# A change to a kernel

A Trainium2 kernel in Tile. Each change is traced through the code before it is run; then its result is given, and at the end why.

## The inputs

From the reference program:

~~~python
D_MODEL = 1024
BATCH = 1
SEQ = 512
DEPTH = 2
CHUNK = 64
D_PLE = 256
N_EVEN = (DEPTH + 1) // 2
N_ODD = DEPTH // 2
D_FF = 2816
A_HEADS = 8
A_KV_HEADS = 2
A_GROUP = A_HEADS // A_KV_HEADS
A_HEAD_DIM = 64
A_WIDTH = A_HEADS * A_HEAD_DIM
A_KV_WIDTH = A_KV_HEADS * A_HEAD_DIM
A_WINDOW = 128
A_PREV_CHUNKS = A_WINDOW // CHUNK
B_WIDTH = 512
B_BLOCKS = 8
B_BLOCK = B_WIDTH // B_BLOCKS
B_CONV = 4
RG_C = 8.0
AB_PROJ = A_WIDTH + 2 * A_KV_WIDTH + 2 * B_WIDTH
C_HEADS = 8
C_HEAD_DIM = 128
C_WIDTH = C_HEADS * C_HEAD_DIM
C_CONV = 4
C_PROJ = 4 * C_WIDTH + 2 * C_HEADS
DN_ALPHA = (2.0 * DEPTH) ** 0.25
DN_BETA = (8.0 * DEPTH) ** -0.25
LN_EPS = 1e-5
NORM_EPS = 1e-6
NEG = -1e30
kernel_name = 'hybrid_swa_rglru_gdn_deepnorm_macaron'
~~~

The reference program's inputs, by name, type and shape:

~~~text
x: float32 [1, 512, 1024]
p: float32 [2, 1, 512, 256]
ffn1_wg: float32 [2, 1024, 2816]
ffn1_wu: float32 [2, 1024, 2816]
ffn1_wd: float32 [2, 2816, 1024]
ffn2_wg: float32 [2, 1024, 2816]
ffn2_wu: float32 [2, 1024, 2816]
ffn2_wd: float32 [2, 2816, 1024]
ln_g: float32 [2, 3, 1024]
ln_b: float32 [2, 3, 1024]
ple_wg: float32 [2, 1024, 1024]
ple_bg: float32 [2, 1024]
ple_wp: float32 [2, 256, 1024]
ab_w_in: float32 [1, 1024, 1792]
a_sinks: float32 [1, 8]
b_conv_w: float32 [1, 4, 512]
b_conv_b: float32 [1, 512]
b_wa: float32 [1, 8, 64, 64]
b_ba: float32 [1, 512]
b_wx: float32 [1, 8, 64, 64]
b_bx: float32 [1, 512]
b_lam: float32 [1, 512]
ab_w_out: float32 [1, 1024, 1024]
c_w_in: float32 [1, 1024, 4112]
c_conv_w: float32 [1, 4, 3072]
c_a_log: float32 [1, 8]
c_dt_bias: float32 [1, 8]
c_norm_g: float32 [1, 128]
c_w_out: float32 [1, 1024, 1024]
~~~

## The kernel

This version passes the check below. Parts that the changes do not touch are left out, as marked.

~~~python
import numpy as np
import concourse.bass as bass
import concourse.bacc as bacc
import concourse.tile as tile
from concourse import mybir
from concourse.bass_utils import run_bass_kernel_spmd
F32 = mybir.dt.float32
F32R = mybir.dt.float32r
AF = mybir.ActivationFunctionType
ALU = mybir.AluOpType
AX = mybir.AxisListType
P = 128
T = 512
D = 1024
DFF = 2816
KD = D // P
MF = DFF // P
NB = T // P
FULL = slice(0, T)
HALVES = (slice(0, T // 2), slice(T // 2, T))
# ... lines 21 to 29 stand in the diff
VCOLS = {}
def _vec_layout():
    n = 0
# ... lines 33 to 38 left out
NV = _vec_layout()
CID, CONE, CTRI, CMASK, CIC, CLEV = 0, 128, 256, 384, 512, 544
LEVELS = (1, 2, 4, 8, 16)
NCONST = CLEV + 32 * len(LEVELS)
NEG = -1e30
class Op:
    __slots__ = ("eng", "name", "a", "kw", "out", "ins")
    def __init__(self, eng, name, a, kw):
        self.eng, self.name, self.a, self.kw = eng, name, a, kw
        aps = [x for x in a if isinstance(x, bass.AP)]
        self.out = aps[0]
        self.ins = aps[1:] + [x for n, x in kw.items() if n != "accum_out" and isinstance(x, bass.AP)]
def cells(ap):
    name = ap.tensor.name
    dims = list(ap.ap)
    c0 = ap.offset % dims[0][0]
    c1 = c0 + sum((n - 1) * st for st, n in dims[1:])
    return [(name, c) for c in range(c0 // P, c1 // P + 1)]
class Eng:
    SETS = {AF.Silu: 1, AF.Exp: 2, AF.Gelu_apprx_tanh: 4, AF.Abs_reciprocal_sqrt: 8, AF.Sqrt: 16, AF.Tanh: 7, AF.Abs: 2}
    LAT = 0.13
    def __init__(self, e, kind, k):
        self.e, self.kind, self.k, self.t, self.set = e, kind, k, 0.0, 0
        self.l = Later(self)
    def __getattr__(self, name):
        return lambda *a, **kw: self.issue(Op(self, name, a, kw))
    def issue(self, op):
        getattr(self.e, op.name)(*op.a, **op.kw)
        ready = self.k.ready
# ... lines 68 to 77 left out
    def at(self, op):
        ready = self.k.ready
        return max([ready.get(c, 0.0) for x in op.ins for c in cells(x)] + [0.0])
    def cost(self, op):
        ins, out, kw = op.ins, op.out, op.kw
        n = w = 1
        for d in (ins[0] if ins else out).shape[1:]:
            n *= d
        for d in out.shape[1:]:
            w *= d
        psum = any(x.space == bass.MemoryType.PSUM for x in ins)
        if self.kind == "PE":
# ... lines 90 to 96 stand in the diff
            if op.name in ("tensor_scalar", "tensor_copy", "memset") and not psum:
                return 0.065 + 0.00053 * n + 0.062 * small
# ... lines 99 to 101 left out
        if self.kind == "S":
            c = (0.053 if psum else 0.095) + 0.00083 * n + (0.093 if "accum_out" in kw else 0)
            c += 0.093 * sum(isinstance(kw.get(x), bass.AP) for x in ("scale", "bias"))
            if op.name == "activation":
                m = self.SETS.get(op.a[2])
                if m is not None and not (m & self.set):
                    self.set = m if m != 7 else 2
                    c += 1.29
# ... lines 110 to 116 stand in the diff
    def __getattr__(self, name):
        return lambda *a, **kw: Op(self.eng, name, a, kw)
class Kern:
    def __init__(self, tc, a, order):
        self.tc, self.nc, self.a, self.order = tc, tc.nc, a, order
        self.ready, self.avail = {}, {}
# ... lines 123 to 131 stand in the diff
        self.banks = [0.0] * 8
    def name(self, s):
        self.cnt += 1
        return f"{s}{self.cnt}"
    def tl(self):
        return self.big.tile([P, T], F32, tag="T", name=self.name("t"))
    def quarters(self):
        t = self.tl()
        return [t[:, c * P:(c + 1) * P] for c in range(4)]
    def tiny(self, n=8):
        if n <= 8:
            return self.tpool.tile([P, 8], F32, tag="y", name=self.name("y"))[:, 0:n]
        return self.t32pool.tile([P, 32], F32, tag="y32", name=self.name("y"))[:, 0:n]
    def st32(self):
        return self.spool.tile([P, 32], F32, name=self.name("s"))
    def ps(self):
        self.until(lambda: self.banks)
        return self.take_bank()
    def take_bank(self):
        t = self.banks.pop(0)
        p_ = self.psp.tile([P, T], F32, tag="ps", name=self.name("ps"))
        self.avail[p_.tensor.name] = t
        return p_
    def bank(self, keep=2):
        while len(self.banks) <= keep:
            yield None
        return self.take_bank()
    def psfree(self, eng):
        self.banks.append(eng.t + 0.1)
# ... lines 161 to 172 left out
    def tick(self, share=None):
# ... lines 174 to 203 left out
    def spawn(self, gen, prio=3):
        return self.enlist([gen, None, prio])
    def enlist(self, g):
        n = sum(1 for o in self.gens if o[2] <= g[2])
        self.gens.insert(n, g)
        return g
    def until(self, cond):
        n = 0
        while not cond():
            if not self.tick():
                at = [self.due_at(g[1]) for g in self.gens if g[1] is not None]
                self.PE.t = max(self.PE.t + 0.02, min(at) if at else 0.0)
            n += 1
            assert n < 100000
    def settle(self, *aps):
        at = max([self.ready.get(c, 0.0) for x in aps for c in cells(x)] + [0.0])
        while at > self.PE.t + 0.05:
# ... lines 221 to 264 stand in the diff
        xh, xl = xh.bitcast(F32R), xl.bitcast(F32R)
        ops = ((wl, xh), (wh, xh), (wh, xl))
        if self.nslot <= HSLOT:
            ops = ((wh, xh), (wh, xl), (wl, xh))
        for n, op in enumerate(ops):
# ... lines 270 to 275 stand in the diff
            self.ready[c] = at
    def split(self, src, eng=None):
        xh, xl = self.tl(), self.tl()
        yield self.V.l.tensor_copy(xh.bitcast(F32R), src) if eng is self.V else self.S.l.copy(xh.bitcast(F32R), src)
        yield self.V.l.tensor_tensor(xl.bitcast(F32R), src, xh, ALU.subtract)
        return xh, xl
    def transposes(self, out, src, n=NB):
        return [self.PE.l.transpose(out[:, c * P:(c + 1) * P], src[:, c * P:(c + 1) * P], self.ident) for c in range(n)]
    def group(self, descs, x, nk=KD, halves=False):
        ps = [self.ps() for _ in descs]
        ws = {}
        for cs in (HALVES if halves else (FULL,)):
            for k in range(nk):
                xh, xl = x(k, cs)
                for m, (p_, d) in enumerate(zip(ps, descs)):
                    if (k, m) not in ws:
                        ws[k, m] = self.w(d(k))
                    self.mm3(p_[:, cs], ws[k, m], xh[:, cs], xl[:, cs], k == 0, k == nk - 1)
                    if not halves:
                        del ws[k, m]
        return ps
    def mtile(self, desc, x, nk=KD):
        p_ = self.ps()
        for k in range(nk):
            xh, xl = x(k, FULL)
            self.mm3(p_, self.w(desc(k)), xh, xl, k == 0, k == nk - 1)
        return p_
    def x(self, k, cs):
        half = 0 if cs.stop == T // 2 else 1
        self.until(lambda: self.napply[half] > k)
        return self.xh[k], self.xl[k]
    def h(self, k, cs):
        self.until(lambda: self.hs[k] is not None)
        return self.hs[k]
    def y(self, k, cs):
        self.until(lambda: self.ys[k] is not None)
# ... lines 312 to 338 stand in the diff
        def first(p_):
            yield V.l.scalar_tensor_tensor(xf[0], p_, fac, xf[0], ALU.mult, ALU.add)
            self.psfree(V)
            hi, lo = yield from self.split(xf[0])
            pc = yield from self.bank(0)
            yield [PE.l.matmul(pc, self.ones128, hi.bitcast(F32R), start=True, stop=False),
                   PE.l.matmul(pc, self.ones128, lo.bitcast(F32R), start=False, stop=True)]
            yield V.l.tensor_tensor(xf[0], xf[0], pc, ALU.subtract)
            st["q"], st["s"] = self.tl(), self.tl()
            for m in range(1, KD):
                yield V.l.scalar_tensor_tensor(xf[m], xf[m], ALPHA, pc, ALU.mult, ALU.subtract)
            self.psfree(V)
            yield S.l.activation(st["q"], xf[0], AF.Square)
            st["c"] = True
        def take(m, p_, cs, free, add):
            while not st["c"]:
                yield None
            yield V.l.scalar_tensor_tensor(xf[m][:, cs], p_[:, cs], fac, xf[m][:, cs], ALU.mult, ALU.add)
            if free:
                self.psfree(V)
            sq = self.tl()
            yield S.l.activation(sq[:, cs], xf[m][:, cs], AF.Square)
            a, s, q = xf[m][:, cs], st["s"][:, cs], st["q"][:, cs]
            yield add.l.tensor_tensor(s, xf[0][:, cs] if m == 1 else s, a, ALU.add)
            yield add.l.tensor_tensor(q, q, sq[:, cs], ALU.add)
            for half in range(2):
                if cs == FULL or cs == HALVES[half]:
                    st["taken"][half] += 1
        if ngroup:
            ps = self.group([desc(m) for m in range(ngroup)], y, nk)
        else:
            ps = [self.mtile(desc(0), y, nk)]
# ... lines 371 to 378 stand in the diff
            self.spawn(self.load_p(i), 2)
        ms = range(KD - nhalf, KD)
        ps = {}
        ws = {}
        self.xh, self.xl = [None] * KD, [None] * KD
        self.napply = [0, 0]
        st["p"] = [self.ps() for _ in range(2)]
        for half, cs in enumerate(HALVES):
            for m in ms:
                if half == 0 or nhalf == 1:
                    ps[m] = self.ps()
                for k in range(nk):
                    if half == 0:
                        ws[m, k] = self.w(desc(m)(k))
                    yh, yl = y(k, cs)
# ... lines 394 to 396 left out
        self.ahead = 6
    def tail(self, i, l, half, cs, st):
        S, V, PE = self.S.l, self.V.l, self.PE.l
# ... lines 400 to 403 left out
        for p_, a in ((p1, st["s"][:, cs]), (p2, st["q"][:, cs])):
            t = self.tl()
            hi, lo = t[:, 0:n].bitcast(F32R), t[:, n:T].bitcast(F32R)
# ... lines 407 to 415 left out
        yield S.activation(A, w, AF.Abs_reciprocal_sqrt, bias=self.epsln)
# ... lines 417 to 426 left out
        S, V = self.S.l, self.V.l
# ... lines 428 to 434 left out
        x, xh, xl, u, w = self.xf[k][:, cs], self.xh[k][:, cs], self.xl[k][:, cs], t[:, 0:n], t[:, n:T]
        yield V.scalar_tensor_tensor(u, x, self.lgm[:, cc:cc + 1], A, ALU.mult, ALU.mult)
        yield S.activation(w, mA, AF.Identity, bias=self.col("ln_b", cc), scale=self.lgp[:, cc:cc + 1])
# ... lines 438 to 442 left out
        self.napply[half] = k + 1
    def load_p(self, i):
        self.p = [None, None]
        for k in range(2):
            t = self.tl()
            self.nc.sync.dma_start(t, self.a["p"][i, k])
            self.landing(t, 6.0)
            self.p[k] = yield from self.split(t)
# ... lines 451 to 454 left out
        def evac(m, p_):
            t = self.tl()
            yield self.S.l.copy(t, p_)
            self.psfree(self.S)
            self.pp[m] = t
        for m in ms:
            self.spawn(evac(m, self.mtile(lambda k: ("ple_wp", i, k, m), px, 2)), 1.5)
    def ple(self, i):
        S, V = self.S.l, self.V.l
        last = i == 1
        new = [None] * KD
        def evac(m, p_, cs=FULL):
            t = self.tl()[:, cs]
            yield S.activation(t, p_[:, cs], AF.Tanh, bias=self.hbg[:, i * KD + m:i * KD + m + 1], scale=0.5)
            self.psfree(self.S)
            while m not in self.pp:
                yield None
            x = self.xf[m][:, cs]
            yield V.scalar_tensor_tensor(t, t, 1.0, self.pp[m][:, cs], ALU.add, ALU.mult)
            yield V.scalar_tensor_tensor(x, t, 0.5, x, ALU.mult, ALU.add)
            if last:
                self.nc.sync.dma_start(self.a["out"][m, :, cs], x)
            else:
                new[m] = yield from self.split(x)
        self.ple_p(i, range(NP1, NP2))
        first = self.group([lambda k, m=m: ("ple_wg", i, k, m) for m in range(4)], self.x, halves=True)
# ... lines 481 to 486 left out
        if last:
            ws = {}
            for cs in (HALVES[0], slice(256, 384), slice(384, T)):
                p_ = self.ps()
                for k in range(KD):
                    if k not in ws:
                        ws[k] = self.w(("ple_wg", i, k, m))
                    xh, xl = self.x(k, cs)
                    self.mm3(p_[:, cs], ws[k], xh[:, cs], xl[:, cs], k == 0, k == KD - 1)
                self.spawn(evac(m, p_, cs), 1)
        if last:
            self.until(lambda: not self.gens)
            return
        def x(k, cs):
# ... lines 501 to 506 stand in the diff
        yield S.activation(e, x, AF.Abs)
        yield S.activation(e, e, AF.Exp, scale=-1.0)
        yield V.tensor_scalar(s2, e, 2.0, None, ALU.add)
        yield V.reciprocal(s2, s2)
        yield V.tensor_tensor(s, e, s2, ALU.mult)
        yield V.tensor_tensor(s2, s, s, ALU.mult)
        yield V.tensor_scalar(p_, s2, 1.0 / 17, None, ALU.mult)
        for k in range(7, 0, -1):
            yield V.scalar_tensor_tensor(p_, p_, 1.0 / (2 * k + 1), s2, ALU.add, ALU.mult)
        yield V.scalar_tensor_tensor(p_, p_, 1.0, s, ALU.add, ALU.mult)
# ... lines 517 to 519 left out
    def mixer_ab(self):
        S, V = self.S.l, self.V.l
# ... lines 522 to 528 left out
        self.on, self.done = {}, {}
# ... lines 530 to 533 left out
        def evac(m, p_):
            kind, j = m
# ... lines 536 to 562 left out
        first = (("k", 0), ("v", 0), ("q", 0), ("bx", 0))
        for m, p_ in zip(first, self.group([din(m) for m in first], self.x, halves=True)):
# ... lines 565 to 572 left out
    def attn(self, j, hh, q):
        S, V, PE = self.S.l, self.V.l, self.PE.l
        h = 4 * hh + j
        rows = slice(64 * hh, 64 * hh + 64)
        on = self.on[j]
# ... lines 578 to 631 left out
    def conv(self, p_, cols, bias=None):
        S, V = self.S.l, self.V.l
# ... lines 634 to 644 left out
        hi, lo = yield from self.split(o)
# ... lines 646 to 648 left out
        x, xh, xl = self.rg[t]
# ... lines 650 to 654 left out
        S, V = self.S.l, self.V.l
        th, ti, w, e = self.tl(), self.tl(), self.tl(), self.tl()
        s2, s4 = self.sp2[:, t:t + 1], self.sp4[:, t:t + 1]
        yield S.activation(w, pa, AF.Tanh, bias=self.hba[:, t:t + 1], scale=0.5)
        self.psfree(self.S)
        yield S.activation(ti, px, AF.Tanh, bias=self.hbx[:, t:t + 1], scale=0.5)
        self.psfree(self.S)
        yield S.activation(th, w, AF.Tanh, bias=s2, scale=s2)
        yield S.activation(w, w, AF.Exp, bias=s4, scale=s4)
# ... lines 664 to 681 left out
        S = self.S.l
        while self.sqrt < 4:
            yield None
        yield [S.activation(self.rg[t], self.rg[t], AF.Sqrt) for t in range(4)]
        self.sqrt = 5
        while any(b is None for b in self.bg):
            yield None
        yield [S.activation(b, b, AF.Gelu_apprx_tanh) for b in self.bg]
        self.sqrt = 6
    def mixer_c(self):
        S, V = self.S.l, self.V.l
# ... lines 693 to 699 left out
        def evac(m, p_):
            kind, h = m
            if kind == "z":
                t = self.tl()
                yield S.activation(t, p_, AF.Silu)
                self.psfree(self.S)
                self.zs[h] = t
                return
            ti = {"q": 0, "k": 8, "v": 16}[kind] + h
            o = yield from self.conv(p_, [self.col("c_conv_w", j * 24 + ti) for j in range(4)])
            yield S.activation(o, o, AF.Silu)
            self.kqv[m] = o
        order = c_order()
        first = order[:4]
# ... lines 714 to 716 left out
        for m, p_ in zip(first, self.group([din(m) for m in first], self.x, halves=True)):
# ... lines 718 to 721 left out
    def ba_proj(self):
        S, V, G, PE = self.S.l, self.V.l, self.G.l, self.PE.l
# ... lines 724 to 739 left out
        pc = yield from self.bank()
# ... lines 741 to 762 left out
    def gdn(self, h):
        S, V, G, PE = self.S.l, self.V.l, self.G.l, self.PE.l
# ... lines 765 to 794 left out
        yield [S.activation(blk(dt, c), blk(dt, c), AF.Exp, bias=hc(self.ngc, c)) for c in range(NB)] + [
            S.activation(egb, egb, AF.Exp)]
# ... lines 797 to 807 left out
        yield [PE.matmul(blk(pN, c), blk(kn, c), blk(kn, c), start=True, stop=True) for c in range(NB)]
# ... lines 809 to 822 left out
        Uf, at = self.tl(), self.tl()
        yield G.memset(Uf, 0.0)
        pA = yield from self.bank()
        yield [PE.matmul(blk(pA, c), blk(kn, c), blk(q, c), start=True, stop=True) for c in range(NB)]
# ... lines 827 to 852 left out
        pairs = [(c, slice(o, o + 32), slice(o + 32, o + 64), slice(32 * c, 32 * c + 32)) for c in range(NB) for o in (0, 64)]
        pw = yield from self.bank()
        yield [PE.matmul(pw[g, cc], N3[f, c, g], Tt[f, cc], start=True, stop=True) for c, f, g, cc in pairs]
# ... lines 856 to 858 left out
        yield [PE.matmul(pw[f, cc], Y[g, cc], U[g, cc], start=True, stop=True) for c, f, g, cc in pairs]
        yield [V.tensor_scalar(Uf3[o:o + 32, :, o + 32:o + 64], c3(pw[o:o + 32, 0:P]), -1.0, None, ALU.mult) for o in (0, 64)]
        self.psfree(self.V)
        lo, hi = slice(0, 64), slice(64, 128)
        pw = yield from self.bank()
        yield [PE.transpose(pw[lo, 64 * c:64 * c + 64], Uf3[lo, c, lo], self.ident[lo, lo]) for c in range(NB)]
        TA = self.tl()
# ... lines 866 to 880 left out
        st = None
        r_, vn, sa, sb = self.quarters()
        sso, rq = self.tiny(4), self.tiny(4)
        for c in range(NB):
# ... lines 885 to 894 left out
            if c < NB - 1:
                yield PE.matmul(pw[:, 2 * P:3 * P], blk(kdec, c), vn, start=True, stop=True)
                s2 = (sa, sb)[c % 2]
# ... lines 898 to 901 left out
                st = s2
# ... lines 903 to 905 left out
        yield S.activation(blk(junk, 3), blk(po, 3), AF.Square, accum_out=sso[:, 3:4])
# ... lines 907 to 914 left out
        on = self.tl()
# ... lines 916 to 925 left out
    def run(self):
        tc, nc, a = self.tc, self.nc, self.a
        V = self.V
        from contextlib import ExitStack
        with ExitStack() as es:
# ... lines 931 to 933 left out
            self.tpool = pool(name="tiny", bufs=48)
            self.t32pool = pool(name="tiny32", bufs=10)
            self.wraw = pool(name="wraw", bufs=NRAW)
            self.big = pool(name="big", bufs=NBIG)
            self.dpool = pool(name="dram", bufs=1, space=bass.MemoryType.DRAM)
            self.psp = pool(name="psum", bufs=8, space=bass.MemoryType.PSUM)
# ... lines 940 to 948 stand in the diff
            at = 1.7
            def load(t, src):
                nonlocal at
                nc.sync.dma_start(t, src)
                at += 0.0057 * t.shape[1] / 4
# ... lines 954 to 972 stand in the diff
            o2 = self.const.tile([P, 2 * P], F32R, name="o2")
            self.ones128, self.ones1024 = o2[:, 0:P], o2[:, P:2 * P]
            sm = self.const.tile([P, 16], F32, name="sm")
            self.epsln, self.one, self.mhalf = sm[:, 0:1], sm[:, 1:2], sm[:, 8:16]
# ... lines 977 to 979 left out
            G = self.G
            G.memset(sm[:, 0:1], LN_EPS)
            G.memset(sm[:, 1:8], 1.0)
            G.memset(sm[:, 8:16], -0.5)
# ... lines 984 to 989 stand in the diff
                    self.napply = [k + 1, k + 1]
            self.sp2, self.sp4 = der[:, 120:124], der[:, 124:128]
            def constants():
                V = self.V.l
                yield V.tensor_scalar(self.ones128, self.ones, 1.0 / P, None, ALU.mult)
# ... lines 995 to 1005 left out
            self.spawn(split_x())
            self.spawn(constants(), 5)
            for i in range(2):
                self.ffn(i, 1, 0)
# ... lines 1010 to 1012 left out
                else:
                    self.mixer_c()
# ... lines 1015 to 1026 stand in the diff
            ("bg", 0), ("g", 3), ("bg", 1), ("bg", 2), ("bg", 3))
def c_order():
    o = []
# ... lines 1030 to 1033 left out
def consts():
    c = np.zeros((P, NCONST), np.float32)
    i = np.arange(P)
# ... lines 1037 to 1043 left out
        same = (r // (2 * s)) == (q // (2 * s))
# ... lines 1045 to 1050 left out
def alibi():
# ... lines 1052 to 1054 left out
    key = np.concatenate([own, prev, own], 1)
# ... lines 1056 to 1059 left out
def pack_tile(w, d):
    name, i, k, m = d
    rows = slice(k * P, (k + 1) * P)
    if name == "ab_in":
        kind, j = m
# ... lines 1065 to 1067 left out
        c0 = {"k": 512, "v": 640, "bx": 768, "bg": 1280}[kind] + j * P
# ... lines 1069 to 1074 left out
    if name == "c_in":
        kind, h = m
        c0 = {"q": 0, "k": 1024, "v": 2048, "z": 3072}[kind] + h * P
        return w["c_w_in"][0][rows, c0:c0 + P]
    if name == "c_out":
        return w["c_w_out"][0][rows, m * P:(m + 1) * P]
    if name in ("b_wa", "b_wx"):
        t = np.zeros((P, P), np.float32)
        t[0:64, 0:64] = w[name][0, 2 * m]
        t[64:, 64:] = w[name][0, 2 * m + 1]
        return t
# ... lines 1086 to 1092 stand in the diff
    order = []
    with tile.TileContext(nc) as tc:
        with tc.manual_schedule():
            Kern(tc, a, order).run()
    return nc, order
# ... lines 1098 to 1106 stand in the diff
        assert cols.shape == (P, n), (name, cols.shape)
        vec[:, c:c + n] = cols
    feat = lambda v: v.reshape(-1, P).T
    for name in ("ln_g", "ln_b", "ple_bg", "b_conv_w", "b_conv_b", "b_ba", "b_bx", "b_lam", "c_conv_w", "c_norm_g"):
        put(name, feat(w[name]))
    for name in ("a_sinks", "c_a_log", "c_dt_bias"):
# ... lines 1113 to 1119 stand in the diff
        "cst": consts(),
        "w16": np.ascontiguousarray(w16),
# ... lines 1122 to 1124 left out
    o = np.asarray(r.results[0]["out"]).reshape(D, T)
    return np.ascontiguousarray(o.T).reshape(1, T, D)
~~~

## The check

Each version is built for the chip and then run in the instruction-level simulator with its race detector on. The run must end, and the outputs must be finite and agree with the reference within bounds. A version can fail by a data race, a semaphore race, a deadlock, NaN or inf, wrong values, a read of memory that it has not written, or a refusal by the build. The simulator fills memory that was never written with NaN and refuses most reads of bytes that still belong to an earlier tile. Tile gives a tile its slot at its first write; tiles of one tag take their slots in the order in which the code first writes them, while other ready work may be reordered; a deadlock over slots is found when the kernel is built. The race detector takes semaphore waits and drains, with what follows from them, as order. Queue order serves between TensorE's matmuls and transposes, except in the row-tile case below; on another engine it does not order a compute instruction's write after an earlier compute instruction's read, whatever the distance. It also counts as data races, when nothing orders them, two engines on one PSUM bank and 32-partition quadrant, reads included; two matmuls from different row tiles of one tiling mode into one bank and quadrant; and two Pool instructions in which different Q7 cores both read or both write the same 16 partitions, the cores being counted from each operand's start partition. A wait on an engine's compute instruction covers its earlier compute instructions. Most reads of SBUF or PSUM bytes last written under another tensor's name are refused, padding included.

## Change 1, to the kernel above

~~~diff
--- before.py
+++ after.py
@@ -21,9 +21,46 @@
 NSLOT = 8
 HSLOT = 4
 FIRST = ((0, 2), (2, 4), (4, 8))
-NRAW = 3
-NTILES = 4 * 3 * KD * MF + 2 * (KD + 2) * KD + (14 + 8) * KD + 8 + (32 + 8) * KD
-NUNITS = -(-NTILES // NSLOT)
+NRAW = 5
+HT = T // 2
+TA, TB = slice(0, HT), slice(HT, T)
+PARTS = (6, 8, 8)
+NPLAIN = 2
+def stream_plan():
+    def ffn():
+        o = [("P", NPLAIN * 2 * KD)]
+        for n, part in enumerate(PARTS):
+            o += [("S", KD // 2)] * (part - (NPLAIN if n == 0 else 0))
+            last = n == len(PARTS) - 1
+            o += [("S", part // 2)] * (KD // 2 - last)
+            o += [("P", 2 * part)] * last
+        return o
+    o = []
+    for mixer in ((14 + 8) * KD + 8, (32 + 8) * KD):
+        o += ffn() + [("P", mixer + 2 * NP1)] + ffn() + [("P", KD * KD + 2 * (KD - NP1))]
+    return o
+class Stream:
+    def __init__(self):
+        self.raw, self.steps, self.items = [], [], []
+        run = 0
+        for kind, n in stream_plan() + [("S", 0)]:
+            if kind == "P":
+                run += n
+                continue
+            while run:
+                m = min(run, NSLOT)
+                for c in range(0, m, HSLOT):
+                    self.steps.append(("P", len(self.raw), c, min(HSLOT, m - c)))
+                self.raw.append(m * P)
+                run -= m
+            if n:
+                self.items.append((len(self.steps), len(self.raw), n))
+                self.steps += [("S", len(self.items) - 1, r) for r in PRODUCTS]
+                self.raw += [2 * n * P] * 2
+        self.off = [0]
+        for c in self.raw:
+            self.off.append(self.off[-1] + c * P)
+PRODUCTS = ("a11", "a12", "s2", "s3", "s1", "a22", "s4")
 ALPHA = float((2.0 * 2) ** 0.25)
 LN_EPS = 1e-5
 NORM_EPS = 1e-6
@@ -90,7 +127,7 @@
             if op.name == "transpose":
                 return max(0.027, 0.000417 * w)
             if ins[0].dtype == F32R:
-                return max(0.107, 0.000417 * w) + 0.0025
+                return max(0.107, 0.000417 * w) + 0.0133
             return 2 * max(0.107 * n / P, 0.000417 * w) + 0.004
         small = sum(1 for x in ins[1:] if x.shape[-1] == 1 and n > 1 and len(x.shape) == 2)
         if self.kind == "V":
@@ -110,7 +147,7 @@
             return c
         if ALU.pow in op.a:
             return 0.3 + 0.165 * n
-        return 0.04 + (0.0008 if op.name == "memset" else 0.0023) * n
+        return 0.08 + (0.0008 if op.name == "memset" else 0.0028) * n
 class Later:
     def __init__(self, eng):
         self.eng = eng
@@ -123,9 +160,11 @@
         self.V, self.S = Eng(tc.nc.vector, "V", self), Eng(tc.nc.scalar, "S", self)
         self.G, self.PE = Eng(tc.nc.gpsimd, "G", self), Eng(tc.nc.tensor, "PE", self)
         self.cnt = 0
-        self.nslot = 0
-        self.units, self.raw = {}, {}
-        self.ndma = self.nsplit = 0
+        self.nslot = self.slot = self.pos = 0
+        self.st = Stream()
+        self.units, self.raw, self.uses, self.sums = {}, {}, {}, {}
+        self.ndma = self.nsplit = self.live = 0
+        self.snapscale = 1.0
         self.ahead = 6
         self.gens = []
         self.ticking, self.share = False, 0.0
@@ -221,44 +260,106 @@
             if not self.tick():
                 nxt = [self.due_at(g[1]) for g in self.gens if g[1] is not None]
                 self.PE.t = max(self.PE.t + 0.02, min([at] + nxt))
-    def dma_unit(self, v):
+    def fetch(self):
+        while self.ndma < len(self.st.raw) and self.live < NRAW:
+            t, src = self.rawtile()
+            self.nc.sync.dma_start(t[:, 0:src.shape[1]], src)
+            self.landing(t, 3.5)
+    def rawtile(self):
+        v, c, o = self.ndma, self.st.raw[self.ndma], self.st.off[self.ndma]
         t = self.wraw.tile([P, NSLOT * P], F32, tag="wraw", name=self.name("wr"))
-        self.nc.sync.dma_start(t, self.a["w"][v])
         self.raw[v] = t
-        self.landing(t, 3.5)
+        self.uses[v] = 0
+        self.ndma += 1
+        self.live += 1
+        return t, self.a["w"][o:o + P * c].rearrange("(p c) -> p c", p=P)
+    def used(self, v, last):
+        self.uses[v] += 1
+        if self.uses[v] == last:
+            del self.raw[v]
+            self.live -= 1
+            self.fetch()
     def splitter(self):
-        while self.nsplit < 2 * NUNITS:
-            v = self.nsplit
-            while v > self.nslot // HSLOT + self.ahead:
+        V, S = self.V.l, self.S.l
+        for v, step in enumerate(self.st.steps):
+            while v > self.pos + self.ahead:
                 yield None
-            while self.ndma <= min(v // 2 + NRAW - 1, NUNITS - 1):
-                self.dma_unit(self.ndma)
-                self.ndma += 1
-            r = self.raw[v // 2] if v % 2 == 0 else self.raw.pop(v // 2)
-            r = r[:, (v % 2) * HSLOT * P:(v % 2 + 1) * HSLOT * P]
+            if step[0] == "P":
+                _, u, c, m = step
+                while u not in self.raw:
+                    yield None
+                r, n = self.raw[u][:, c * P:(c + m) * P], m * P
+            else:
+                _, it, which = step
+                _, u, n = self.st.items[it]
+                n *= P
+                if which[0] == "s":
+                    while which not in self.sums.get(it, ()):
+                        yield None
+                    r = self.sums[it].pop(which)[:, 0:n]
+                else:
+                    c = n * (which[2] == "2")
+                    u += which == "a22"
+                    while u not in self.raw:
+                        yield None
+                    r = self.raw[u][:, c:c + n]
             hi, lo = self.tl(), self.tl()
             for c0, c1 in FIRST if v == 0 else ((0, HSLOT),):
                 if c1 <= HSLOT:
-                    c = slice(c0 * P, c1 * P)
-                    yield self.S.l.copy(hi[:, c].bitcast(F32R), r[:, c])
-                    yield self.V.l.tensor_tensor(lo[:, c].bitcast(F32R), r[:, c], hi[:, c], ALU.subtract)
-                    self.units[v] = (hi, lo)
-            self.nsplit += 1
+                    c = slice(c0 * P, min(c1 * P, n))
+                    yield S.copy(hi[:, c].bitcast(F32R), r[:, c])
+                    yield V.tensor_tensor(lo[:, c].bitcast(F32R), r[:, c], hi[:, c], ALU.subtract)
+            self.units[v] = (hi, lo)
+            self.nsplit = v + 1
+            if step[0] == "P":
+                self.used(u, -(-self.st.raw[u] // (HSLOT * P)))
+            elif which[0] == "a":
+                self.used(u, 3 if which == "a22" else 5)
+    def adder(self):
+        G = self.G.l
+        for it, (v, u, n) in enumerate(self.st.items):
+            while v > self.nsplit + SUMAHEAD or v > self.pos + self.ahead + SUMAHEAD:
+                yield None
+            while u + 1 not in self.raw:
+                yield None
+            n *= P
+            r0, r1 = self.raw[u], self.raw[u + 1]
+            a11, a12, a21, a22 = r0[:, 0:n], r0[:, n:2 * n], r1[:, 0:n], r1[:, n:2 * n]
+            s1, s2, s3, s4 = (self.tl() for _ in range(4))
+            done = self.sums[it] = {}
+            yield G.tensor_tensor(s1[:, 0:n], a21, a22, ALU.add)
+            done["s1"] = s1
+            self.used(u + 1, 3)
+            yield G.tensor_tensor(s2[:, 0:n], s1[:, 0:n], a11, ALU.subtract)
+            done["s2"] = s2
+            self.used(u, 5)
+            yield G.tensor_tensor(s3[:, 0:n], a11, a21, ALU.subtract)
+            done["s3"] = s3
+            self.used(u, 5)
+            self.used(u + 1, 3)
+            yield G.tensor_tensor(s4[:, 0:n], a12, s2[:, 0:n], ALU.subtract)
+            done["s4"] = s4
+            self.used(u, 5)
+    def late(self):
+        prio = 0 if self.nsplit <= self.pos + 2 else 4
+        if prio != self.split_gen[2] and self.split_gen in self.gens:
+            self.gens.remove(self.split_gen)
+            self.split_gen[2] = prio
+            self.enlist(self.split_gen)
+        self.until(lambda: self.pos in self.units)
+        self.units.pop(self.pos - 1, None)
     def w(self, desc):
-        u, s = divmod(self.nslot, HSLOT)
-        if s == 0:
-            late = self.nsplit <= u + 2
-            prio = 0 if late else 4
-            if prio != self.split_gen[2] and self.split_gen in self.gens:
-                self.gens.remove(self.split_gen)
-                self.split_gen[2] = prio
-                self.enlist(self.split_gen)
-            self.until(lambda: u in self.units)
-            self.units.pop(u - 1, None)
-        self.order.append(desc)
+        kind, u, c, m = self.st.steps[self.pos]
+        assert kind == "P"
+        if self.slot == 0:
+            self.late()
+        self.order.append(("P", u, c + self.slot, desc))
+        hi, lo = self.units[self.pos]
+        s = slice(self.slot * P, (self.slot + 1) * P)
+        self.slot += 1
+        if self.slot == m:
+            self.slot, self.pos = 0, self.pos + 1
         self.nslot += 1
-        hi, lo = self.units[u]
-        s = slice(s * P, (s + 1) * P)
         return hi[:, s].bitcast(F32R), lo[:, s].bitcast(F32R)
     def mm3(self, out, w, xh, xl, start, stop):
         wh, wl = w
@@ -270,6 +371,76 @@
             self.settle(*op)
             self.PE.matmul(out, *op, start=start and n == 0, stop=stop and n == 2)
             self.tick(SHARE * out.shape[-1] / T)
+    def block(self, descs, forms, pairs, done):
+        kind, it, _ = self.st.steps[self.pos]
+        assert kind == "S" and self.st.items[it][0] == self.pos and self.st.items[it][2] == len(pairs)
+        self.order.append(("S", self.st.items[it][1], descs, pairs))
+        s12, s4q = self.tl(), self.tl()
+        scale = self.snapscale
+        snaps = {"s1": s12[:, TA], "s2": s12[:, TB], "s4": s4q[:, TA], "q1": s4q[:, TB]}
+        have = {}
+        S = self.S.l
+        def snap(name, p_):
+            yield S.activation(snaps[name], p_[:, TA], AF.Copy, scale=scale)
+            have[name] = True
+            self.avail[p_.tensor.name] = self.S.t + 0.1
+        def product(p_, which, start, stop):
+            assert self.st.steps[self.pos][1:] == (it, which)
+            self.late()
+            wh, wl = self.units[self.pos]
+            for n, kp in enumerate(pairs):
+                c = slice(n * P, (n + 1) * P)
+                self.until(lambda: forms(kp, which) is not None)
+                xh, xl = forms(kp, which)
+                for m, (w_, x_) in enumerate(((wl, xh), (wh, xh), (wh, xl))):
+                    op = w_[:, c].bitcast(F32R), x_.bitcast(F32R)
+                    self.settle(*op)
+                    self.PE.matmul(p_[:, TA], *op, start=start and n == 0 and m == 0,
+                                   stop=stop and n == len(pairs) - 1 and m == 2, skip_group_check=True)
+                    self.tick(SHARE * HT / T)
+            self.pos += 1
+        wait = lambda name: self.until(lambda: name in have)
+        R = self.ps()
+        product(R, "a11", True, True)
+        self.spawn(snap("s1", R), 0)
+        X = self.ps()
+        product(X, "a12", True, True)
+        self.spawn(done("c11", X, snaps["s1"], lambda: "s1" in have), 1)
+        wait("s1")
+        product(R, "s2", False, True)
+        self.spawn(snap("s2", R), 0)
+        Q = self.ps()
+        product(Q, "s3", True, True)
+        self.spawn(snap("q1", Q), 0)
+        wait("s2")
+        product(R, "s1", False, True)
+        self.spawn(snap("s4", R), 0)
+        wait("q1")
+        product(Q, "a22", False, True)
+        self.spawn(done("c21", Q, snaps["s2"], lambda: True), 1)
+        self.spawn(done("c22", snaps["q1"], snaps["s4"], lambda: "s4" in have), 1)
+        wait("s4")
+        product(R, "s4", False, True)
+        self.spawn(done("c12", R, None, lambda: True), 1)
+    def halves_split(self, src, hi, lo):
+        yield self.S.l.copy(hi.bitcast(F32R), src)
+        yield self.V.l.tensor_tensor(lo.bitcast(F32R), src, hi, ALU.subtract)
+    def diffs(self, b0, b1, F, key, home=None, free=None):
+        V = self.V.l
+        t12, t34 = self.tl(), self.tl()
+        h12, l12, p3 = (self.tl() for _ in range(3))
+        if home is None:
+            p4 = self.tl()
+            home = (p4[:, TA], p4[:, TB])
+        for which, d, (hi, lo), x, y in (("s1", t12[:, TA], (h12[:, TA], l12[:, TA]), b0[:, TB], b0[:, TA]),
+                                         ("s2", t12[:, TB], (h12[:, TB], l12[:, TB]), b1[:, TB], t12[:, TA]),
+                                         ("s3", t34[:, TA], (p3[:, TA], p3[:, TB]), b1[:, TB], b0[:, TB]),
+                                         ("a22", t34[:, TB], home, b1[:, TA], t12[:, TB])):
+            yield V.tensor_tensor(d, x, y, ALU.subtract)
+            while which == "a22" and free is not None and not free():
+                yield None
+            yield from self.halves_split(d, hi, lo)
+            F[key, which] = (hi, lo)
     def landing(self, t, after=3.0):
         at = self.PE.t + after
         for c in cells(t):
@@ -312,27 +483,193 @@
         return self.ys[k]
     def ffn(self, i, n, l):
         wg, wu, wd = f"ffn{n}_wg", f"ffn{n}_wu", f"ffn{n}_wd"
-        self.hs = [None] * MF
+        S, V, G = self.S.l, self.V.l, self.G.l
         self.ahead = 4
+        xdone, xs, xf = self.xdone, self.xs, self.xf
+        XF, nx = {}, [0]
+        last = len(PARTS) - 1
+        hf, HF, HP = {}, {}, {}
+        scaled = [False]
+        def xforms():
+            for kp in range(KD // 2):
+                while not (xdone(2 * kp) and xdone(2 * kp + 1)):
+                    yield None
+                k0, k1 = 2 * kp, 2 * kp + 1
+                for which, k, cs in (("a11", k0, TA), ("a12", k1, TA), ("s4", k1, TB)):
+                    XF[kp, which] = tuple(t[:, cs] for t in xs(k))
+                yield from self.diffs(xf[k0], xf[k1], XF, kp, tuple(t[:, TB] for t in xs(k0)),
+                                      lambda: self.nplain == NPLAIN)
+            for m in range(KD):
+                yield V.tensor_scalar(xf[m], xf[m], ALPHA, None, ALU.mult)
+            scaled[0] = True
+        def hforms(kp, full):
+            j0, j1 = 2 * kp, 2 * kp + 1
+            while (j0, 0) not in hf:
+                yield None
+            b0 = hf[j0]
+            t, t2 = self.tl(), self.tl() if full else None
+            p0 = [t[:, TA], t2[:, TA] if full else t[:, TB]]
+            yield from self.halves_split(b0[:, TA], *p0)
+            HF[kp, "a11"] = p0
+            if full:
+                while (j0, 1) not in hf:
+                    yield None
+                yield from self.halves_split(b0[:, TB], t[:, TB], t2[:, TB])
+                HP[j0] = (t, t2)
+            while (j1, 0) not in hf:
+                yield None
+            b1 = hf[j1]
+            hi, lo = self.tl(), self.tl()
+            yield from self.halves_split(b1[:, TA], hi[:, TA], lo[:, TA])
+            HF[kp, "a12"] = (hi[:, TA], lo[:, TA])
+            while (j1, 1) not in hf or (j0, 1) not in hf:
+                yield None
+            yield from self.diffs(b0, b1, HF, kp)
+            yield from self.halves_split(b1[:, TB], hi[:, TB], lo[:, TB])
+            HF[kp, "s4"] = (hi[:, TB], lo[:, TB])
+            HP[j1] = (hi, lo)
         def evac(j, pg, pu):
             t = self.tl()
-            yield self.S.l.activation(t, pg, AF.Silu)
+            yield S.activation(t, pg, AF.Silu)
             self.psfree(self.S)
-            yield self.V.l.tensor_tensor(t, t, pu, ALU.mult)
+            yield V.tensor_tensor(t, t, pu, ALU.mult)
             self.psfree(self.V)
-            self.hs[j] = yield from self.split(t)
-        for g in range(MF // 2):
-            descs = []
-            for j in (2 * g, 2 * g + 1):
-                descs.append(lambda k, j=j: (wg, i, k, j))
-                descs.append(lambda k, j=j: (wu, i, k, j))
-            ps = self.group(descs, self.x, halves=g == 0 and n == 2)
-            for j in range(2):
-                self.spawn(evac(2 * g + j, ps[2 * j], ps[2 * j + 1]), 1)
-        self.resid_ln(i, l, 0.5, lambda m: (lambda k: (wd, i, k, m)), self.h, MF, 0, 1)
+            hf[j] = hf[j, 0] = hf[j, 1] = t
+        def gate_up(j):
+            g, u = self.tl(), self.tl()
+            hf[j] = h = g
+            n = [0, 0]
+            def done(name, p_, s, ready):
+                cs = TA if name[2] == "1" else TB
+                half = int(name[2]) - 1
+                while not ready():
+                    yield None
+                if name == "c11":
+                    yield V.tensor_tensor(g[:, cs], p_[:, TA], s, ALU.add)
+                    self.psfree(self.V)
+                    yield S.activation(g[:, cs], g[:, cs], AF.Silu)
+                elif name == "c12":
+                    yield S.activation(g[:, cs], p_[:, TA], AF.Silu)
+                    self.psfree(self.S)
+                elif name == "c21":
+                    yield V.tensor_tensor(u[:, cs], p_[:, TA], s, ALU.add)
+                    self.psfree(self.V)
+                else:
+                    yield G.tensor_tensor(u[:, cs], p_, s, ALU.add)
+                n[half] += 1
+                if n[half] == 2:
+                    yield V.tensor_tensor(h[:, cs], g[:, cs], u[:, cs], ALU.mult)
+                    hf[j, half] = True
+            self.block((lambda k: (wg, i, k, j), lambda k: (wu, i, k, j)),
+                       lambda kp, r: XF.get((kp, r)), range(KD // 2), done)
+        def down(mp, pairs, end):
+            ends = {}
+            def done(name, p_, s, ready):
+                m, cs = 2 * mp + int(name[1]) - 1, TA if name[2] == "1" else TB
+                x = xf[m][:, cs]
+                while not ready() or not scaled[0]:
+                    yield None
+                if s is not None:
+                    yield V.tensor_tensor(x, x, s, ALU.add)
+                if name == "c22":
+                    yield V.tensor_tensor(x, x, p_, ALU.add)
+                else:
+                    yield V.scalar_tensor_tensor(x, p_[:, TA], 0.5, x, ALU.mult, ALU.add)
+                    self.psfree(self.V)
+                ends[m] = ends.get(m, 0) + 1
+                if ends[m] == 2:
+                    end(m)
+            self.snapscale = 0.5
+            self.block((lambda k: (wd, i, k, 2 * mp), lambda k: (wd, i, k, 2 * mp + 1)),
+                       lambda kp, r: HF.get((kp, r)), pairs, done)
+            self.snapscale = 1.0
+        self.nplain = 0
+        self.spawn(xforms(), 2.5)
+        descs = []
+        for j in range(NPLAIN):
+            descs.append(lambda k, j=j: (wg, i, k, j))
+            descs.append(lambda k, j=j: (wu, i, k, j))
+        ps = self.group(descs, self.x, halves=n == 2)
+        for j in range(NPLAIN):
+            self.spawn(evac(j, ps[2 * j], ps[2 * j + 1]), 1)
+        self.nplain = NPLAIN
+        j1 = 0
+        for n_, part in enumerate(PARTS):
+            j0, j1 = j1, j1 + part
+            self.ahead = AHEADS
+            for j in range(j0, j1):
+                if j % 2 == 0:
+                    self.spawn(hforms(j // 2, n_ == last), 1.2)
+                if j >= NPLAIN:
+                    gate_up(j)
+            pairs = range(j0 // 2, j1 // 2)
+            if n_ < last:
+                for mp in range(KD // 2):
+                    down(mp, pairs, lambda m: None)
+        self.ffn_ln(i, l, lambda m: (lambda k: (wd, i, k, m)), down, pairs, HP)
+    def ffn_ln(self, i, l, desc, down, pairs, HP):
+        S, V, G, PE = self.S.l, self.V.l, self.G.l, self.PE.l
+        self.__dict__.pop("x", None)
+        self.xdone, self.xs = lambda k: self.napply[1] > k, lambda k: (self.xh[k], self.xl[k])
+        xf = self.xf
+        st = {"taken": [0, 0], "c": False}
+        ks = range(2 * pairs[0], 2 * pairs[-1] + 2)
+        def first():
+            hi, lo = yield from self.split(xf[0])
+            pc = yield from self.bank(0)
+            yield [PE.matmul(pc, self.ones128, hi.bitcast(F32R), start=True, stop=False),
+                   PE.matmul(pc, self.ones128, lo.bitcast(F32R), start=False, stop=True)]
+            st["q"], st["s"] = self.tl(), self.tl()
+            for m in range(KD):
+                yield V.tensor_tensor(xf[m], xf[m], pc, ALU.subtract)
+            self.psfree(self.V)
+            yield S.activation(st["q"], xf[0], AF.Square)
+            st["c"] = True
+        def take(m, cs, add, p_=None, free=False):
+            while not st["c"]:
+                yield None
+            if p_ is not None:
+                yield V.scalar_tensor_tensor(xf[m][:, cs], p_[:, cs], 0.5, xf[m][:, cs], ALU.mult, ALU.add)
+                if free:
+                    self.psfree(self.V)
+            sq = self.tl()
+            yield S.activation(sq[:, cs], xf[m][:, cs], AF.Square)
+            a, s, q = xf[m][:, cs], st["s"][:, cs], st["q"][:, cs]
+            yield add.l.tensor_tensor(s, xf[0][:, cs] if m == 1 else s, a, ALU.add)
+            yield add.l.tensor_tensor(q, q, sq[:, cs], ALU.add)
+            for half in range(2):
+                if cs == FULL or cs == HALVES[half]:
+                    st["taken"][half] += 1
+        def end(m):
+            self.spawn(first() if m == 0 else take(m, FULL, self.G), 1)
+        for mp in range(KD // 2 - 1):
+            if mp == KD // 2 - 2:
+                self.ahead = AHEADF
+            down(mp, pairs, end)
+        self.S.activation(self.tiny(1), self.epsln, AF.Abs_reciprocal_sqrt)
+        if l != 1:
+            self.spawn(self.load_p(i), 2)
+        self.xh, self.xl = [None] * KD, [None] * KD
+        self.napply = [0, 0]
+        ps, ws = {}, {}
+        st["p"] = [self.ps() for _ in range(2)]
+        for half, cs in enumerate(HALVES):
+            for m in (KD - 2, KD - 1):
+                if half == 0:
+                    ps[m] = self.ps()
+                for k in ks:
+                    if half == 0:
+                        ws[m, k] = self.w(desc(m)(k))
+                    self.until(lambda: k in HP)
+                    yh, yl = HP[k]
+                    self.mm3(ps[m][:, cs], ws[m, k], yh[:, cs], yl[:, cs], k == ks[0], k == ks[-1])
+                self.spawn(take(m, cs, self.V, ps[m], half == 1), 1)
+            self.spawn(self.tail(i, l, half, cs, st), 1)
+        self.ahead = 6
     def resid_ln(self, i, l, fac, desc, y, nk, ngroup, nhalf):
         S, V, G, PE = self.S, self.V, self.G, self.PE
         self.__dict__.pop("x", None)
+        self.xdone, self.xs = lambda k: self.napply[1] > k, lambda k: (self.xh[k], self.xl[k])
         xf = self.xf
         st = {"taken": [0, 0], "c": False}
         V.tensor_scalar(xf[0], xf[0], ALPHA, None, ALU.mult)
@@ -371,8 +708,7 @@
         for m, p_ in enumerate(ps):
             self.spawn(first(p_) if m == 0 else take(m, p_, FULL, True, G), 1)
         for m in range(max(ngroup, 1), KD - nhalf):
-            if m == KD - nhalf - 2 or nk == KD:
-                self.ahead = AHEADF if nk == MF else AHEADO
+            self.ahead = AHEADO
             self.spawn(take(m, self.mtile(desc(m), y, nk), FULL, True, G), 1)
         S.activation(self.tiny(1), self.epsln, AF.Abs_reciprocal_sqrt)
         if l != 1:
@@ -501,6 +837,7 @@
             self.until(lambda: new[k] is not None)
             return new[k]
         self.x = x
+        self.xdone = self.xs = lambda k: new[k]
     def softplus(self, x, n):
         S, V = self.S.l, self.V.l
         e, s, s2, p_, o = (self.tiny(n) for _ in range(5))
@@ -940,9 +1277,7 @@
             self.xf, self.xh, self.xl = [], [], []
             for k in range(KD):
                 self.xf.append(self.tl())
-            r0 = self.wraw.tile([P, NSLOT * P], F32, tag="wraw", name="wr0")
-            self.raw[0] = r0
-            self.ndma = 1
+            r0, w0 = self.rawtile()
             self.vec = self.const.tile([P, NV], F32, name="vec")
             cst = self.const.tile([P, NCONST], F32, name="cst")
             self.w16 = self.const.tile([P, KD * 16], F32, name="w16")
@@ -954,19 +1289,17 @@
                 self.landing(t, at + 0.1)
             load(self.xf[0], a["x"][0])
             for c0, c1 in FIRST:
-                load(r0[:, c0 * P:c1 * P], a["w"][0, :, c0 * P:c1 * P])
+                load(r0[:, c0 * P:c1 * P], w0[:, c0 * P:c1 * P])
                 if c1 == HSLOT:
                     load(self.xf[1], a["x"][1])
             for k in range(2, KD):
                 load(self.xf[k], a["x"][k])
                 if k in (2, 4):
-                    self.dma_unit(self.ndma)
-                    at += 1.46
-                    self.landing(self.raw[self.ndma], at + 0.1)
-                    self.ndma += 1
+                    load(*self.rawtile())
             load(self.vec, a["vec"])
             load(cst, a["cst"])
             load(self.w16, a["w16"])
+            self.fetch()
             self.ident, self.ones = cst[:, CID:CID + P], cst[:, CONE:CONE + P]
             self.tri, self.mask = cst[:, CTRI:CTRI + P], cst[:, CMASK:CMASK + P]
             self.icomp, self.lev = cst[:, CIC:CIC + 32], cst[:, CLEV:NCONST]
@@ -984,6 +1317,8 @@
             self.napply = [0, 0]
             self.xh, self.xl = [None] * KD, [None] * KD
             self.split_gen = self.spawn(self.splitter(), 4)
+            self.spawn(self.adder(), 0.8)
+            self.xdone, self.xs = lambda k: self.napply[1] > k, lambda k: (self.xh[k], self.xl[k])
             def split_x():
                 for k in range(KD):
                     self.xh[k], self.xl[k] = yield from self.split(self.xf[k], self.V if k == 0 else self.S)
@@ -1015,12 +1350,13 @@
                 self.ple_p(i, range(NP1))
                 self.ffn(i, 2, 2)
                 self.ple(i)
-            assert self.nslot == NTILES, (self.nslot, NTILES)
-NBIG = 93
+            assert self.pos == len(self.st.steps), (self.pos, len(self.st.steps))
+NBIG = 89
 NACT = 3
 ZLAG = 4
 NP1, NP2 = 5, 8
 AHEADF, AHEADO = 10, 10
+AHEADS, SUMAHEAD = 6, 4
 PELAG, SHARE, MAXSHARE = 0.15, 0.25, 0.2
 LOOK = 2
 AB_ORDER = (("bx", 1), ("q", 1), ("g", 0), ("bx", 2), ("q", 2), ("g", 1), ("bx", 3), ("q", 3), ("g", 2),
@@ -1086,7 +1422,7 @@
     return w[name][i][rows, m * P:(m + 1) * P]
 def build():
     nc = bacc.Bacc("TRN2", target_bir_lowering=False, num_devices=1)
-    shapes = {"w": (NUNITS, P, NSLOT * P), "x": (KD, P, T), "p": (2, 2, P, T), "vec": (P, NV), "cst": (P, NCONST),
+    shapes = {"w": (Stream().off[-1],), "x": (KD, P, T), "p": (2, 2, P, T), "vec": (P, NV), "cst": (P, NCONST),
               "w16": (P, KD * 16), "bias": (8, P, 384)}
     a = {n: nc.dram_tensor(n, s, F32, kind="ExternalInput").ap() for n, s in shapes.items()}
     a["out"] = nc.dram_tensor("out", (KD, P, T), F32, kind="ExternalOutput").ap()
@@ -1098,9 +1434,20 @@
 def kernel(**inputs):
     w = {n: np.asarray(v) for n, v in inputs.items()}
     nc, order = build()
-    wall = np.zeros((NUNITS, P, NSLOT, P), np.float32)
-    for n, d in enumerate(order):
-        wall[n // NSLOT, :, n % NSLOT, :] = pack_tile(w, d)
+    st = Stream()
+    wall = np.zeros(st.off[-1], np.float32)
+    unit = lambda u: wall[st.off[u]:st.off[u + 1]].reshape(P, st.raw[u])
+    for kind, u, *what in order:
+        if kind == "P":
+            c, d = what
+            unit(u)[:, c * P:(c + 1) * P] = pack_tile(w, d)
+        else:
+            descs, pairs = what
+            for m in range(2):
+                for k in range(2):
+                    for n, kp in enumerate(pairs):
+                        c = k * len(pairs) + n
+                        unit(u + m)[:, c * P:(c + 1) * P] = pack_tile(w, descs[m](2 * kp + k))
     vec = np.zeros((P, NV), np.float32)
     def put(name, cols):
         c, n = VCOLS[name]
@@ -1113,7 +1460,7 @@
         put(name, np.broadcast_to(w[name].reshape(1, -1), (P, w[name].size)))
     w16 = w["c_w_in"][0][:, 4096:4112].reshape(KD, P, 16).transpose(1, 0, 2).reshape(P, KD * 16)
     arrays = {
-        "w": wall.reshape(NUNITS, P, NSLOT * P),
+        "w": wall,
         "x": np.ascontiguousarray(w["x"][0].T).reshape(KD, P, T),
         "p": np.ascontiguousarray(w["p"][:, 0].transpose(0, 2, 1)).reshape(2, 2, P, T),
         "vec": vec,
~~~

### Trace

1. The diff, hunk by hunk.
   - Constants: `NRAW` 3→5, `stream_plan`, `Stream` and `PRODUCTS` replace the fixed units.
   - Cost numbers for PE and Pool change, which affects only issue order.
   - State: `pos`, `slot`, `live`, `uses`, `sums`.
   - `fetch`, `rawtile`, `used`: tag `wraw` and the flat DRAM tensor `w`.
   - `splitter` and `adder`: tag `T`, Pool adds.
   - `late`, `w`: consumption by step.
   - `block`, `halves_split`, `diffs`: three PSUM banks per block, columns `TA`.
   - `ffn`, `ffn_ln`: seven-product gate/up and down, `hf`, `HF`, `HP`, `xf`.
   - `resid_ln`, `ple`: `xdone`, `xs`.
   - `run`: `load(*self.rawtile())`, `adder` spawned; `NBIG` 93→89.
   - Host: `wall` is packed by `order`.

2. Algebra. Is `block` a correct 2x2 product? Host packing puts m in unit `u + m` and k in the column half, so `a11` is (m0,k0), `a12` (m0,k1), `a21` (m1,k0), `a22` (m1,k1). The adder gives s1=a21+a22, s2=s1-a11, s3=a11-a21, s4=a12-s2. `diffs` gives t1=B12-B11, t2=B22-t1, t3=B22-B12, and for `"a22"` B21-t2. R holds P1=a11·B11, then U2=P1+s2·t2, then U4=U2+s1·t1, then U4+s4·B22=C12. X holds a12·B21 and c11=X+P1. Q holds s3·t3, then plus a22·(B21-t2); c21=Q+U2, and c22=q1+U4. All four match Winograd's form, and the sign of the fourth T term is absorbed by adding.

3. Scale in `down`. Snaps carry 0.5 through `scale`, read when `block` starts. c11, c21 and c12 add 0.5 of PSUM; c22 adds `s` and `p_`, both already scaled snaps. Each contributes exactly half of its product.

4. Accumulation with `start=False` after `stop=True`. R's first matmul has start; later products use no start. The Trainium skill's PSUM page says such a matmul adds where the bit is set and overwrites where clear, and that ScalarE or VectorE accesses do not alter bits. Columns `TA` all got their bits from `a11`. No other group shares the bank. `skip_group_check=True` is given. The hardware allows reading a partial sum in mid-group when synchronised.

5. Could the next product overwrite R before its snap reads it? `wait("s1")` precedes `product(R, "s2", False, True)`, and `have[name]` is set after the snap's yield. The snap therefore comes first in program order, and Tile tracks the write-after-read. The same holds for s2, s4 and q1. c21 uses `lambda: True`, but `wait("s2")` came earlier.

6. Bank accounting: `self.ps()` is called three times. In `gate_up`, c11, c12 and c21 each call `psfree`; in `down` the else branch does so for the same three. c22 touches only SBUF, so Pool never reads PSUM. VectorE takes one PSUM tensor per instruction.

7. Raw units. For an S item, unit u gets uses: adder s2, s3, s4 (3) and splitter a11, a12 (2), total 5. Unit u+1: adder s1, s3 (2) and splitter a22 (1), total 3. Both match `used(u, 5)` and `used(u + 1, 3)`. For P, 1024 columns give two steps of 4 and `-(-1024 // 512)`=2. A short run: mixer 184 + 10 + next plain 32 = 226, so 28 full units and one of 2 tiles, one step with m=2 and one use. `live` reaches at most 5, equal to `NRAW`.

8. Does adder wait for splitter while splitter waits for adder? At step v+2 splitter needs `s2`; then `nsplit` is v+2 and adder's gate `v > nsplit + 4` is false. Its other gate is looser than splitter's by 4. It needs u+1 in raw; an item holds two units and five may live, so fetch can proceed. No cycle.

9. Step counts. Part 0: plain 2 columns take 2·2·8=32 P tiles, then 4 gate_up items of n=4, then 4 down items of n=3. Part 1: 8 and 4 with n=4. Part 2: 8, then 3 downs, then 16 P tiles. `ffn_ln` runs mp 0..2 and then m=6,7 over 8 `ks`: 16. The assertion in `block` on `len(pairs)` gets 4, 3, 4. 6+8+8=22=`MF`. The largest S unit is 2·4·128=1024 columns, the tile's width.

10. `diffs` for x writes the a22 operand into `xs(k0)` columns `TB`. Is that half still needed? The plain group reads `self.x` through all columns; `free` requires `self.nplain == NPLAIN`, set after `group` has returned with all matmuls issued. Later products take k0 only from `TA` and k1's `TB` for s4. `ffn_ln` replaces `self.xh` before the next readers.

11. `xf` multiplied by `ALPHA` in place: it follows every `diffs` call in the same generator, and `down` waits for `scaled[0]`. First contribution after scaling, so the residual is ALPHA·x + 0.5·y. `ffn_ln` does not scale again.

12. `HP` and `HF`. With `full`, j0's hi is `t` and lo is `t2`, both halves written before `HP[j0]`; j1 gets `TA`, then `TB`, before `HP[j1]`. Without `full`, lo sits in `t[:, TB]`. Every matmul operand was written through a `bitcast(F32R)` output.

13. `first` subtracts `pc` from all xf while some downs still add; both are additive, so order does not matter. For m of 1 to 5, `take` squares m only after its two `ends`, and after `st["c"]`. Could take(2) add into `s` before take(1) writes it? m=1 ends with mp 0's c21 and c22, spawned before mp 0's last product; m=2 needs mp 1's c11. The order likely follows enlistment; the scheduler's lines are left out.

14. `xdone` tests only `napply[1] > k`, but columns `TA` are from half 0. The half 0 tail is spawned before the half 1 matmuls, at equal priority, so it normally leads; not enforced by a printed line. A reversal seems remote.

15. Space. Two more `wraw` slots of 4 KiB add 8 KiB; four fewer `T` slots of 2 KiB remove 8 KiB. Pool tags stay. Are 89 `T` slots enough? Standing: 8 xf, 16 x hi/lo, in a block XF 5 per pair × 4 = 20, six pairs' weight parts about 14 to 16, sums 4 to 8, H of a part 8, H forms about 6 to 7 per pair × 4 = 28 falling in as XF still lives. The sum is near 89 but some tiles (t12, t34, g, u) die on the way, so the total cannot be formed exactly. A slot deadlock is the main residual risk.

16. Pool operands all start at partition 0, so Q7 cores coincide between instructions. `load(*self.rawtile())` passes tile and slice of 1024 columns; equal shapes.

17. Weighing: algebra, bank order, raw counts and step counts close. The riskiest new access is the accumulation into R after snaps, closed by `wait("s1")` and its siblings. Slot pressure of tag `T` stays open, without a demonstrated cycle. The forecast is a pass.

Verdict before the run: it passes the check (chance of passing: 72 in 100).

### Result

The version deadlocked.

~~~text
DeadlockException: Deadlock detected!
Tile wr2091_10160 (needed by I-10161, InstDMACopy from kernel.py::266) is waiting for a slot of tag 'wraw' of pool 'wraw' (bufs=5); all of that tag's slots are held by wr2016_9757, wr2031_9845, wr2044_9903, wr2060_9991, wr2077_10071.
Tile t2069_10012 (needed by I-10104, InstTensorCopy from kernel.py::103) is waiting for a slot of tag 'T' of pool 'big' (bufs=89); all of that tag's slots are held by t1489_7153, t1491_7165, t1497_7188, t1502_7212, t1504_7218, t1505_7219, t1507_7221, t1508_7222, t1510_7224, t1511_7225, t1516_7236, t1518_7243, t1519_7244, t1521_7273, t1522_7274, t1524_7278, t1525_7279, t1527_7292, t1528_7293, t1530_7315, t1531_7316, t1543_7406, t1544_7407, t1545_7408, t1574_7607, t1575_7608, t1576_7609, t1588_7655, t1589_7656, t1590_7657, t1593_7676, t1594_7677, t1595_7678, t1841_8906, t1869_9051, t1870_9052, t [cut]
If the tiles on a line above must be live at the same time, raise bufs= for their tag or give some of them another tag.
  line 1436, in kernel: nc, order = build()
  line 1430, in build: with tile.TileContext(nc) as tc:
~~~

## Trying a fix

`t2069` gets none of the 89 `T` slots; its holder list is cut. `wr2091` waits behind five `wraw` tiles, likely because their readers need `T` slots. Step 15 left this total open and omitted the five `pp` tiles that `ple_p(i, range(NP1))` keeps through the second `ffn`. Standing: 8 `xf`, 16 `xh`/`xl`, 5 `pp`, 12 `XF`, together 41. Four pairs of `hforms` add 28, making 69. `AHEADS` 6 admits seven steps, 14 tiles plus up to 2 retiring; blocks hold 2 to 4, early sums up to 7: about 96. The change's `NBIG = 89` and lookahead set this off. A repair needs fewer live tiles or more slots. `NRAW` 3 still holds an item's two units, and pays for 93 slots.

~~~diff
--- before.py
+++ after.py
@@ -22,5 +22,5 @@
 HSLOT = 4
 FIRST = ((0, 2), (2, 4), (4, 8))
-NRAW = 5
+NRAW = 3
 HT = T // 2
 TA, TB = slice(0, HT), slice(HT, T)
@@ -1352,10 +1352,10 @@
                 self.ple(i)
             assert self.pos == len(self.st.steps), (self.pos, len(self.st.steps))
-NBIG = 89
+NBIG = 93
 NACT = 3
 ZLAG = 4
 NP1, NP2 = 5, 8
-AHEADF, AHEADO = 10, 10
-AHEADS, SUMAHEAD = 6, 4
+AHEADF, AHEADO = 8, 10
+AHEADS, SUMAHEAD = 3, 2
 PELAG, SHARE, MAXSHARE = 0.15, 0.25, 0.2
 LOOK = 2
~~~

`AHEADS` 3 removes six weight tiles, `SUMAHEAD` 2 about one sum, and four slots are added at equal space, so the peak near 96 falls to about 89 of 93. `AHEADF` 8 spares four more in `ffn_ln`. Three raw tiles match the three startup loads and cannot close a cycle, since a step needs only its own item's two units. Left-out mixer code and value errors hidden behind the build remain the risk. Chance of passing: 72 in 100.

The patched version passed the check.

The build now completes and the check passes, so the patch cures the fault for the check, though it was not run on a chip. `SUMAHEAD` 2 removes two sums, not "about one sum": only `s4` stays unsplit, where 4 left three. It gives up split and sum lookahead and two raw tiles of prefetch; `NRAW` and `NBIG` return to their earlier values. No hunk was tested alone, and smaller lookahead might suffice with `NBIG` 89. The peaks of about 96 and 89 are estimates from the printed code, since the list of holders is cut.

## Why change 1 failed

The deciding rule is in the message: tiles that must be live together need as many slots of their tag. Before the change, `NBIG` was 93 and `ffn` kept neither `XF` and `HF` operands nor Pool sums beside the weight parts. The bounds at `splitter` and `adder` limit steps, not slots, so `bufs` has to cover the tiles they run ahead with, together with those standing in the second `ffn`, wherever the last uses of these tiles come after the next tile's first write.

On a chip. The build stops while the instructions are being ordered, so no program exists and nothing reaches a chip.

The trace in hindsight. Step 15 had the right place and left it open: "The sum is near 89 but some tiles (t12, t34, g, u) die on the way". It assumed that the dying tiles made room, without a recount. Its own terms add to 98 to 104, which is not near 89. Only three tiles per pair last in `XF` (12, not 20), while `hforms` keeps 7 per pair, or 8 when `full`.

Step 8 concluded "No cycle" from the step gates and raw units alone, though splitter and adder both call `self.tl()`.

Step 7 has a smaller slip: the 16 P tiles ending `ffn()` merge into the same run, so it is 16 + 184 + 10 + 32 = 242, 30 full units and one of 2 tiles. The remainder stays the same.

To carry over. When a change adds long-lived tiles or lookahead to one slot tag, or lowers its `bufs`, sum the tiles that must be live together in every phase, including those an earlier helper leaves for a later reader, and add the lookahead that the gates admit. A tile may wait for a slot safely only if some holder's last use can run without it.
